# A change to a kernel

A Trainium2 kernel in Tile for eight cores. Each change is traced through the code before it is run; then its result is given, and at the end why.

## The inputs

From the reference program:

~~~python
D_MODEL = 1024
BATCH = 1
SEQ = 512
DEPTH = 1
CHUNK = 64
POOL_WINDOWS = (2, 4, 8, 16)
N_POOL_GROUPS = len(POOL_WINDOWS)
POOL_WIDTH = D_MODEL // 2
POOL_GROUP_DIM = POOL_WIDTH // N_POOL_GROUPS
SSM_HEAD_DIM = 64
SSM_WIDTH = 3 * D_MODEL // 2
SSM_HEADS = SSM_WIDTH // SSM_HEAD_DIM
SSM_GROUPS = 4
SSM_STATE = 128
CONV_WIDTH = 4
MIX_WIDTH = POOL_WIDTH + SSM_WIDTH
CONV_CHANNELS = SSM_WIDTH + 2 * SSM_GROUPS * SSM_STATE
IN_PROJ_WIDTH = POOL_WIDTH + SSM_WIDTH + CONV_CHANNELS + SSM_HEADS
D_FF = 2816
FFN_RES_WEIGHT = 0.5
N_SUBLAYERS = 3
NORM_EPS = 1e-5
kernel_name = "hybrid_pool_ssd_macaron_adaln_block"
_first_inputs = setup_float32
~~~

The reference program's inputs, by name, type and shape, before any split over the cores:

~~~text
x: bfloat16 [1, 512, 1024]
c: bfloat16 [1, 1024]
w_ada: bfloat16 [1, 1024, 9216]
b_ada: bfloat16 [1, 9216]
norm_g: bfloat16 [1, 3, 1024]
ffn1_in: bfloat16 [1, 1024, 5632]
ffn1_out: bfloat16 [1, 2816, 1024]
w_in: bfloat16 [1, 1024, 4632]
w_pool: bfloat16 [1, 4, 128, 128]
pool_scale: bfloat16 [1, 512]
conv_w: bfloat16 [1, 4, 2560]
conv_b: bfloat16 [1, 2560]
dt_bias: bfloat16 [1, 24]
a_log: bfloat16 [1, 24]
d_skip: bfloat16 [1, 24]
ssm_norm_g: bfloat16 [1, 1536]
w_out: bfloat16 [1, 2048, 1024]
ffn2_in: bfloat16 [1, 1024, 5632]
ffn2_out: bfloat16 [1, 2816, 1024]
final_g: bfloat16 [1024]
~~~

## The kernel

This version passes the check below. Parts that the changes do not touch are left out, as marked.

~~~python
import ml_dtypes
import numpy as np
import concourse.bass as bass
import concourse.tile as tile
from concourse import mybir
BF, F32 = mybir.dt.bfloat16, mybir.dt.float32
AF = mybir.ActivationFunctionType
ALU = mybir.AluOpType
AX = mybir.AxisListType
CORE8 = ("core_a", "core_b", "hbm")
GROUPS = [list(range(8))]
EPS = 1e-5
NH = 2
T = 256
J = 32
def input_shard_spec():
    return {
        "c": (None, CORE8),
        "w_ada": (None, CORE8, None),
        "ffn1_out": (None, CORE8, None),
        "ffn2_out": (None, CORE8, None),
        "w_pool": (None, ("core_a", "core_b"), None, "hbm"),
# ... lines 23 to 30 left out
    ident = np.eye(128, dtype=np.float32)
# ... lines 32 to 42 left out
        bands.append(np.concatenate([first, rest, prev], axis=1))
# ... lines 44 to 49 left out
def kernel(tc, ins, outs):
# ... lines 51 to 59 left out
    with ExitStack() as es:
        pool = es.enter_context(tc.sbuf_pool(name="sbuf", bufs=1))
        work = es.enter_context(tc.sbuf_pool(name="work", bufs=2))
        psum = es.enter_context(tc.psum_pool(name="psum", bufs=8))
        def pt(shape, dt, name):
            return pool.tile(shape, dt, name=name)
        def ps(dt=F32, cols=512):
            return psum.tile([128, cols], dt, name="ps", tag="ps")
        def bk(v):
            return v.unsqueeze(2).to_broadcast([128, 8, J])
        def bj(v):
            return v.unsqueeze(1).to_broadcast([128, 8, J])
        def b3(v, n):
            return v.unsqueeze(2).to_broadcast([128, 3, n])
        crow = pt([1, 128], BF, "crow")
        ADA_N = [16, 8, 24, 24]
        ADA_B = [0, 16, 24, 48]
        wa = [pt([128, 128 * n], BF, f"wa{i}") for i, n in enumerate(ADA_N)]
        x_sb = [pt([128, 2, 1024], BF, f"x{h}") for h in range(NH)]
        x_own = pt([64, 1024], BF, "x_own")
        rowsA = pt([104, 128], BF, "rowsA")
# ... lines 81 to 88 left out
        wtm = pt([128, 8, 387], BF, "wtm")
        wpool = pt([128, 64], BF, "wpool")
        wo = pt([128, 2, 1024], BF, "wo")
        w2, w2o = w1, w1o
        ident, upper, lower, ones, forbid = (tabs[:, a, :] for a in range(5))
        ada_r = [pt([128, 8, n], F32, f"ada_r{i}") for i, n in enumerate(ADA_N)]
        rs_r = [[pt([128, 8, T], BF, f"rs{s}{h}") for h in range(NH)] for s in range(2)] + [None]
        ag_r = [[pt([128, 8 * J, 8], BF, f"ag{s}{h}") for h in range(NH)] for s in range(2)]
        ss_r = [pt([128, 8, 2], F32, f"ss{h}") for h in range(NH)]
        LAST = [(0, 0, 32), (1, 0, 16), (1, 16, 16)]
        rs_r[2] = [pt([128, 8, 8 * n], BF, f"rs2{i}") for i, (_, _, n) in enumerate(LAST)]
        fin_r = [pt([4 * n, 8, 256], BF, f"fin{i}") for i, (_, _, n) in enumerate(LAST)]
        bufs = ada_r + sum(rs_r, []) + sum(ag_r, []) + ss_r + fin_r
        es.enter_context(tc.manual_schedule())
        cc = es.enter_context(tc.collective(replica_groups=GROUPS, shared_outs=[b[:] for b in bufs], sems=len(bufs)))
        sem_of = {id(b): s for b, s in zip(bufs, cc.sems)}
        def gather(dst, src, pattern="R p f -> S p R f", view=None):
            n = cc.remote_dma_broadcast_einops(dst[:] if view is None else view, src, remote_sem=sem_of[id(dst)], repeat=pattern)
            cc.wait_inc(sem_of[id(dst)], n, acquire=[dst[:]])
        def alltoall(dst, src):
            n = cc.remote_dma_broadcast_einops(dst[:], src, remote_sem=sem_of[id(dst)], rearrange="R p S f -> S p R f")
            cc.wait_inc(sem_of[id(dst)], n, acquire=[dst[:]])
        queue = []
        WINDOW = 4
        def sync_dep(inst, on, why):
            tc.add_manual_dep(inst.ins, on.ins.name, mybir.DependencyInfo(mybir.DependencyClass.Sync, mybir.DependencyReason.DATA), reason=why)
        def load(dst, src, behind=None, window=None):
            window = window or WINDOW
            i = nc.sync.dma_start(out=dst, in_=src)
            if behind is not None:
                sync_dep(i, behind, "load gate")
            elif len(queue) >= window:
                sync_dep(i, queue[-window], "load window")
            queue.append(i)
        w_ada = ins["w_ada"][0]
        def load_ada(i, parts, behind=None):
            n = 128 * ADA_N[i] // parts
            for q in range(parts):
                load(wa[i][:, q * n:q * n + n], w_ada[:, 128 * ADA_B[i] + q * n:128 * ADA_B[i] + q * n + n], behind)
                behind = None
        def load_x(h):
            load(x_sb[h][:], ins["x"][0, T * h:T * h + T, :].rearrange("(a p) d -> p a d", a=2))
        def load_ffn_in(dst, src, windows=(WINDOW,) * 8, pause=0, between=None):
            f = src[0].rearrange("(k p) (g f) -> p k g f", p=128, g=2)
            for i, (k, window) in enumerate(zip((0, 4, 1, 5, 2, 6, 3, 7), windows)):
                if between and i == pause:
                    between()
                load(dst[:, k, :].rearrange("p (g f) -> p g f", g=2), f[:, k, :, bass.ds(sp * 352, 352)], window=window)
        def load_ffn_out(dst, src):
            for k in range(2):
                load(dst[:, k, :], src[0, 128 * k:128 * k + 128, :])
            load(dst[0:96, 2, :], src[0, 256:352, :])
        wi = ins["w_in"][0].rearrange("(k p) f -> p k f", p=128)
        sg = sp // 2
        def load_w_in(dst, off, n, step):
            for k in range(0, 8, step):
                load(dst[:, k:k + step, :], wi[:, k:k + step, bass.ds(off, n)])
        def small_loads1():
            nc.gpsimd.dma_start(out=rowsA[0:72, :], in_=ins["b_ada"][0].rearrange("(m p) -> m p", p=128))
            nc.gpsimd.dma_start(out=rowsA[72:96, :], in_=ins["norm_g"][0].rearrange("s (m p) -> (s m) p", p=128))
            nc.gpsimd.dma_start(out=rowsA[96:104, :], in_=ins["final_g"].rearrange("(m p) -> m p", p=128))
            nc.gpsimd.dma_start(out=rowsB[20:21, :], in_=ins["ssm_norm_g"][:, 0:128])
            nc.gpsimd.dma_start(out=rowsB[21:22, 0:64], in_=ins["ssm_norm_g"][:, 128:192])
            nc.gpsimd.dma_start(out=rowsB[21:22, 64:128], in_=ins["pool_scale"][:, :])
        def small_loads2():
            cw, cb = ins["conv_w"][0], ins["conv_b"]
            xs0 = gp * 192
            bg = (gp // 2) * 128
            chan = [(xs0, 128), (xs0 + 128, 64), (bg + 1536, 128), (bg + 2048, 128)]
            for i, (o, n) in enumerate(chan):
                nc.gpsimd.dma_start(out=rowsB[4 * i:4 * i + 4, 0:n], in_=cw[:, bass.ds(o, n)])
                nc.gpsimd.dma_start(out=rowsB[16 + i:17 + i, 0:n], in_=cb[:, bass.ds(o, n)])
        def small_loads3():
            for i, nm in enumerate(("dt_bias", "a_log", "d_skip")):
                nc.gpsimd.dma_start(out=small[:, i, :], in_=ins[nm][:, :].to_broadcast([128, 3]))
            nc.gpsimd.dma_start(out=sel[:], in_=t_pair[bass.ds(gp, 1), :, :].rearrange("o p a -> (o p) a"))
            nc.gpsimd.dma_start(out=bands[:], in_=t_bands[bass.ds(gp // 2, 1), :, :].rearrange("o p (a b) -> (o p) a b", a=3))
# ... lines 166 to 176 left out
        WINDOW = 3
# ... lines 178 to 187 left out
        def late_loads(behind):
            wout = ins["w_out"][0]
            load(wo[:, 0, :], wout[bass.ds(sp * 192 + 512, 128), :], behind)
            load(wo[0:64, 1, :], wout[bass.ds(sp * 192 + 640, 64), :])
            load(wo[64:128, 1, :], wout[bass.ds(sp * 64, 64), :])
            load_ada(3, 3)
            load_ffn_in(w2, ins["ffn2_in"])
            load_ffn_out(w2o, ins["ffn2_out"])
        warm = pt([128, 512], BF, "warm")
        unit = pt([1, 1], BF, "unit")
        nc.vector.memset(unit[:], 1.0)
        nc.vector.memset(warm[:], 0.0)
        def spin(n):
            pw = psum.tile([128, 512], F32, name="ps", tag="ps")
            for _ in range(n):
                nc.tensor.matmul(pw[:, :], warm[:, 0:128], warm[:], start=True, stop=True)
        nc.scalar.preload_act_table(AF.Silu)
        csil = pt([128, 1], BF, "csil")
        spin(5)
        pc = psum.tile([128, 512], F32, name="ps", tag="ps")
        nc.tensor.matmul(pc[:, 0:1], crow[:, :], unit[:, :], start=True, stop=True)
        spin(3)
        modv = pt([128, 72], F32, "modv")
        gs = pt([128, 3, 8], F32, "gs")
        hgate = pt([128, 3, 8], F32, "hgate")
        cols = pt([128, 128], F32, "cols")
        def ada_send(i, copy=nc.scalar.copy):
            n = ADA_N[i]
            p = ps()
            for m in range(n):
                nc.tensor.matmul(p[:, m:m + 1], wa[i][:, m * 128:m * 128 + 128], csil[:], start=True, stop=True)
            part = work.tile([128, n], F32, name="part", tag=f"part{i}", bufs=1)
            copy(part[:], p[:, 0:n])
            gather(ada_r[i], part[:])
        def ada_recv(i):
            n, base = ADA_N[i], ADA_B[i]
            red = work.tile([128, n], F32, name="red", tag=f"red{i}", bufs=1)
            nc.vector.tensor_reduce(red[:], ada_r[i][:].rearrange("p r n -> p n r"), axis=AX.X, op=ALU.add)
            nc.vector.tensor_tensor(modv[:, base:base + n], red[:], cols[:, base:base + n], op=ALU.add)
        def shift(s, k):
            return modv[:, 24 * s + k:24 * s + k + 1]
        def make_gs(s):
            nc.vector.scalar_tensor_tensor(gs[:, s, :], modv[:, 24 * s + 8:24 * s + 16], 1.0, cols[:, 72 + 8 * s:80 + 8 * s], op0=ALU.add, op1=ALU.mult)
        def make_gate(s, f):
            nc.vector.tensor_scalar(hgate[:, s, :], modv[:, 24 * s + 16:24 * s + 24], f, None, op0=ALU.mult)
        def cols_a():
            p = ps(BF, 128)
            nc.tensor.transpose(p[:, 0:104], rowsA[:, :], ident[0:104, 0:104])
            nc.vector.tensor_copy(cols[:, 0:104], p[:, 0:104])
        def cols_b():
            p = ps(BF, 128)
            nc.tensor.transpose(p[:, 0:22], rowsB[:, :], ident[0:22, 0:22])
            nc.vector.tensor_copy(cols[:, 104:126], p[:, 0:22])
        def rsqrt_steps(src, count, n, res):
            v, y, e, r = (work.tile([128, n], F32, name=f"rs_{m}", tag=f"rs_{m}{n}") for m in "vyer")
            nc.vector.tensor_scalar(v[:], src, 64.0 / 9.0 / count, EPS * 64.0 / 9.0, op0=ALU.mult, op1=ALU.add)
            yield
            nc.vector.tensor_scalar(y[:].bitcast(mybir.dt.int32), v[:].bitcast(mybir.dt.int32), -0.5, 1597463007.0, op0=ALU.mult, op1=ALU.add)
            yield
            nc.vector.tensor_tensor(e[:], y[:], y[:], op=ALU.mult)
            yield
            nc.vector.tensor_tensor(e[:], e[:], v[:], op=ALU.mult)
            yield
            nc.vector.scalar_tensor_tensor(r[:], e[:], -10.0 / 3.0, e[:], op0=ALU.add, op1=ALU.mult)
            yield
            nc.vector.scalar_tensor_tensor(r[:], r[:], 5.0, y[:], op0=ALU.add, op1=ALU.mult)
            res.append(r)
        def rsqrt_of_mean(src, count, n):
            res = []
            for _ in rsqrt_steps(src, count, n, res):
                pass
            return res[0]
        hT1 = pt([128, 8, 2 * T], BF, "hT1")
        def norm1_pre(h):
            ssq = work.tile([128, 2], F32, name="ssq")
            xn = x_sb[h]
            junk = [hT1[:, 4 * a:4 * a + 4, T * h:T * h + T] for a in range(2)]
            xv = [xn[:, a, :].rearrange("p (k t) -> p k t", k=4) for a in range(2)]
            nc.scalar.activation(junk[0], xv[0], AF.Square, accum_out=ssq[:, 0:1])
            nc.vector.scalar_tensor_tensor(junk[1], xv[1], 1.0, xv[1], op0=ALU.mult, op1=ALU.mult, accum_out=ssq[:, 1:2])
            yield
            rstd = rsqrt_of_mean(ssq[:], 1024, 2)
            for a in range(2):
                yield
                nc.vector.tensor_scalar(xn[:, a, :], x_sb[h][:, a, :], rstd[:, a:a + 1], None, op0=ALU.mult)
        def norm1_t(h):
            xn = x_sb[h]
            banks = []
            for kk in range(2):
                p = psum.tile([128, 4, T], BF, name="ps", tag="ps")
                banks.append(p)
                for k4 in range(4):
                    k = 4 * kk + k4
                    for a in range(2):
                        nc.tensor.transpose(p[:, k4, a * 128:a * 128 + 128], xn[:, a, k * 128:k * 128 + 128], ident)
            return banks
        KORD = [0, 4, 1, 5, 2, 6, 3, 7]
        def norm1_evict(h, banks):
            for k in KORD:
                dst, src = hT1[:, k, T * h:T * h + T], banks[k // 4][:, k % 4, :]
                if k < 4:
                    nc.vector.tensor_scalar(dst, src, gs[:, 0, k:k + 1], shift(0, k), op0=ALU.mult, op1=ALU.add)
                else:
                    nc.scalar.activation(dst, src, AF.Identity, bias=shift(0, k), scale=gs[:, 0, k:k + 1])
                    yield
        MJ = [128, 128, 96]
        def swish_mul(u, j, pa, pb):
            m = MJ[j]
            sa = work.tile([128, T], F32, name="sa", bufs=3)
            nc.scalar.activation(sa[0:m, :], pa[0:m, 0:T], AF.Silu)
            nc.vector.tensor_tensor(u[0:m, j, :], sa[0:m, :], pb[0:m, 0:T], op=ALU.mult)
        def ffn_in_kouter(w, rhs, u):
            pa, pb = [ps() for _ in range(3)], [ps() for _ in range(3)]
            def mm(i, j):
                k = KORD[i]
                for dst, off in ((pa[j], 0), (pb[j], 352)):
                    nc.tensor.matmul(dst[0:MJ[j], 0:T], w[:, k, off + 128 * j:off + 128 * j + MJ[j]], rhs(k), start=i == 0, stop=i == 7)
            for i in range(6):
                for j in range(3):
                    mm(i, j)
                    yield
            for j in range(3):
                mm(6, j)
                mm(7, j)
                swish_mul(u, j, pa[j], pb[j])
                if j < 2:
                    yield
        def ffn_in(w, rhs, u):
            for j in range(3):
                m = MJ[j]
                pa, pb = ps(), ps()
                for dst, off in ((pa, 0), (pb, 352)):
                    for k in range(8):
                        nc.tensor.matmul(dst[0:m, 0:T], w[:, k, off + 128 * j:off + 128 * j + m], rhs(k), start=k == 0, stop=k == 7)
                        if k == 3:
                            yield
                    if off:
                        swish_mul(u, j, pa, pb)
                    yield
        def out_proj(s, h, ktiles, j0=0, nj=J):
            ys = work.tile([128, 8, 8, nj], BF, name="ys", tag=f"ys{nj}", bufs=2)
            nk = len(ktiles)
            for d0 in range(0, 8, 4):
                p = [ps() for _ in range(4)]
                def mm(d, i):
                    w, act = ktiles[i]
                    rhs = act.rearrange("p (s j) -> p s j", s=8)[:, :, j0:j0 + nj]
                    nc.tensor.matmul(p[d][:, 0:8 * nj], w[:, (d0 + d) * 128:(d0 + d) * 128 + 128], rhs, start=i == 0, stop=i == nk - 1)
                for i in range(nk - 1):
                    for d in range(4):
                        mm(d, i)
                for d in range(4):
                    mm(d, nk - 1)
                    dst, src, scale = ys[:, :, d0 + d, :], p[d][:, 0:8 * nj].rearrange("p (s j) -> p s j", s=8), hgate[:, s, d0 + d:d0 + d + 1]
                    if d % 2 == 0:
                        nc.vector.tensor_scalar(dst, src, scale, None, op0=ALU.mult)
                    else:
                        nc.scalar.activation(dst, src, AF.Copy, scale=scale)
                if d0 == 4:
                    alltoall(rs_r[s][h + (j0 > 0)], ys[:].rearrange("p s d j -> p s (d j)"))
                yield
        xT = [pt([128, 8, J], F32, f"xT{h}") for h in range(NH)]
        def own_xT():
            p = psum.tile([128, 8, 64], BF, name="ps", tag="ps")
            for k in range(8):
                nc.tensor.transpose(p[:, k, :], x_own[:, k * 128:k * 128 + 128], ident[0:64, 0:64])
            for h in range(NH):
                nc.vector.tensor_copy(xT[h][:], p[:, :, 32 * h:32 * h + 32])
        last_add = [None]
        def reduce_norm(src, x, nj, res, fine):
            p = ps()
            for r in range(8):
                nc.tensor.matmul(p[:, 0:8 * nj], ident, src[:, r, :], start=r == 0, stop=r == 7)
            last_add[0] = nc.vector.tensor_tensor(x, x, p[:, 0:8 * nj].rearrange("p (k j) -> p k j", k=8), op=ALU.add)
            sq = work.tile([128, 8, nj], BF, name="sq", tag=f"sq{nj}")
            nc.scalar.activation(sq[:], x, AF.Square)
            yield
            q = ps()
            for k in range(8):
                nc.tensor.matmul(q[:, 0:nj], ones, sq[:, k, :], start=k == 0, stop=k == 7)
            for _ in rsqrt_steps(q[:, 0:nj], 1024, nj, res):
                if fine:
                    yield
        def norm_gather(s, h, fine=False):
            res = []
            rn = reduce_norm(rs_r[s][h], xT[h][:], J, res, fine)
            next(rn)
            yield
            xg = work.tile([128, 8, J], F32, name="xg")
            nc.gpsimd.tensor_tensor(xg[:], xT[h][:], bk(gs[:, s + 1, :]), op=ALU.mult)
            yield from rn
            if fine:
                yield
            rstd = res[0]
            t1 = work.tile([128, 8, J], F32, name="t1")
            nc.vector.tensor_tensor(t1[:], xg[:], bj(rstd[:]), op=ALU.mult)
            if fine:
                yield
            hs = work.tile([128, J, 8], BF, name="hs", bufs=2)
            sh = modv[:, 24 * (s + 1):24 * (s + 1) + 8]
            nc.vector.tensor_tensor(hs[:].rearrange("p j k -> p k j"), t1[:], bk(sh), op=ALU.add)
            dst = ag_r[s][h]
            gather(dst, hs[:].rearrange("p j k -> p (j k)"), view=dst[:].rearrange("p (r j) k -> p r (j k)", r=8))
            yield
        conv_d = pt([128, 4, 4, 128], BF, "conv_d")
        smallf = pt([128, 3, 3], F32, "smallf")
# ... lines 394 to 396 left out
        CM = [(256, 128), (384, 64), (0, 128), (128, 128)]
# ... lines 398 to 404 left out
        neg_half = pt([128, 2], F32, "neg_half")
        yT = [pt([128, 2, T], BF, f"yT{h}") for h in range(NH)]
        def conv_diagonals(*which):
            for i in which:
                for tp in range(4):
                    nc.gpsimd.tensor_scalar(conv_d[:, i, tp, :], ident, cols[:, 104 + 4 * i + tp:105 + 4 * i + tp], 0.0, op0=ALU.mult, op1=ALU.add)
        def clear():
            nc.gpsimd.memset(dsk[:], 0.0)
            nc.gpsimd.memset(dsk_full[:], 0.0)
            nc.gpsimd.memset(neg_half[:], -0.5)
            for z in zf:
                nc.gpsimd.memset(z[:], 0.0)
            for i in range(4):
                nc.gpsimd.memset(cu[i][:, 0:3], 0.0)
        def mixer_consts():
            nc.vector.tensor_copy(smallf[:], small[:])
            for hd in range(3):
                q0 = 64 * (hd % 2)
                nc.vector.tensor_scalar(dsk[q0:q0 + 64, 64 * hd:64 * hd + 64], ident[q0:q0 + 64, q0:q0 + 64], smallf[q0:q0 + 64, 2, hd:hd + 1], 0.0, op0=ALU.mult, op1=ALU.add)
            for hd in range(2):
                q0 = 64 * hd
                nc.vector.tensor_scalar(dsk_full[q0:q0 + 64, q0:q0 + 64], ident[q0:q0 + 64, q0:q0 + 64], smallf[q0:q0 + 64, 2, hd:hd + 1], 0.0, op0=ALU.mult, op1=ALU.add)
        zf = [pt([128, 4 * (8 * n + 1)], BF, f"zf{i}") for i, (_, _, n) in enumerate(LAST)]
        keep = {0: {}, 1: {}}
        def mix_tm(h):
            hh = ag_r[0][h]
            dtr = keep[h]["dtr"] = work.tile([128, 2, 3], F32, name="dtr")
            for c in range(2):
                p = ps()
                for k in range(8):
                    nc.tensor.matmul(p[:, 0:323], hh[:, 128 * c:128 * c + 128, k], wtm[:, k, 0:323], start=k == 0, stop=k == 7)
                nc.vector.tensor_tensor(dtr[:, c, :], p[:, 128:131], smallf[:, 0, :], op=ALU.add)
                keep[h]["zcopy"] = nc.vector.tensor_copy(zu[:, 2 * h + c, :], p[:, 0:323])
                yield
        def exp_table():
            nc.scalar.preload_act_table_set("natural_log_exp_and_others")
        def make_negA():
            nc.scalar.activation(negA[:], smallf[:, 1, :], AF.Exp)
            nc.vector.tensor_scalar(negA[:], negA[:], -1.0, None, op0=ALU.mult)
        def mix_dt(h):
            d2 = keep[h]["dtr"][:].rearrange("p c h -> p (c h)")
            ab = work.tile([128, 6], F32, name="ab")
            nc.vector.scalar_tensor_tensor(ab[:], d2, -1.0, d2, op0=ALU.mult, op1=ALU.min)
            nc.scalar.activation(ab[:], ab[:], AF.Exp)
            nc.scalar.activation(ab[:], ab[:], AF.Ln, bias=1.0)
            yield
            dtv = work.tile([128, 6], F32, name="dtv")
            nc.vector.scalar_tensor_tensor(dtv[:], d2, 0.0, ab[:], op0=ALU.max, op1=ALU.add)
            av = work.tile([128, 2, 3], F32, name="av")
            nc.vector.tensor_tensor(av[:], dtv[:].rearrange("p (c h) -> p c h", c=2), negA[:].unsqueeze(1).to_broadcast([128, 2, 3]), op=ALU.mult)
            hl = work.tile([128, 2, 6], BF, name="hl")
            a6 = av[:].rearrange("p c h -> p (c h)")
            nc.vector.tensor_copy(hl[:, 0, :], a6)
            nc.vector.tensor_tensor(hl[:, 1, :], a6, hl[:, 0, :], op=ALU.subtract)
            yield
            eseg = work.tile([128, 2, 3, 128], BF, name="eseg")
            ee = work.tile([128, 3, 2, 3], F32, name="ee")
            keep[h].update(dtv=dtv, ee=ee, eseg=eseg)
            q = ps()
            for m, mat in enumerate((upper, lower, ones)):
                for l in range(2):
                    nc.tensor.matmul(q[:, 6 * m:6 * m + 6], mat, hl[:, l, :], start=l == 0, stop=l == 1)
            ncs = work.tile([128, 6], F32, name="ncs")
            nc.vector.tensor_scalar(ncs[:], q[:, 0:6], -1.0, None, op0=ALU.mult)
            for c in range(2):
                p = ps()
                nc.tensor.matmul(p[:, 0:384], ident, forbid.unsqueeze(1).to_broadcast([128, 3, 128]), start=True, stop=False, skip_group_check=True)
                for hd in range(3):
                    for l in range(2):
                        nc.tensor.matmul(p[:, 128 * hd:128 * hd + 128], hl[:, l, 3 * c + hd:3 * c + hd + 1].to_broadcast([128, 128]), upper, start=False, stop=hd == 2 and l == 1, skip_group_check=True)
                for hd in range(3):
                    nc.scalar.activation(eseg[:, c, hd, :], p[:, 128 * hd:128 * hd + 128], AF.Exp, bias=ncs[:, 3 * c + hd:3 * c + hd + 1])
            nc.scalar.activation(ee[:].rearrange("p a c h -> p (a c h)"), q[:, 0:18], AF.Exp)
        def mix_cm(h, order):
            hh = ag_r[0][h]
            qs = {}
            def mm(i):
                o, n = CM[i]
                p = ps()
                for k in range(8):
                    nc.tensor.matmul(p[0:n, 0:T], wcm[:, k, o:o + n], hh[:, :, k], start=k == 0, stop=k == 7)
                nc.vector.tensor_copy(cu[i][0:n, 3 + T * h:3 + T * h + T], p[0:n, 0:T])
            def conv(i):
                n = CM[i][1]
                qs[i] = ps()
                q = qs[i][0:n, 0:T]
                for tp in range(4):
                    nc.tensor.matmul(q, conv_d[0:n, i, tp, 0:n], cu[i][0:n, T * h + tp:T * h + tp + T], start=tp == 0, stop=tp == 3)
            keep[h]["qs"] = qs
            for what, i in ((o[0], int(o[1])) for o in order.split()):
                (mm if what == "m" else conv)(i)
                yield
        def silu_table():
            nc.scalar.preload_act_table(AF.Silu)
        def silu(h, *which):
            qs = keep[h]["qs"]
            for i in which:
                n = CM[i][1]
                nc.scalar.activation(cx[i][0:n, T * h:T * h + T], qs[i][0:n, 0:T], AF.Silu, bias=cols[0:n, 120 + i:121 + i])
        def gates(h):
            nc.scalar.activation(gz[:, 2 * h:2 * h + 2, :], zu[:, 2 * h:2 * h + 2, 131:323], AF.Silu)
        def pool_branch(h):
            pp = ps()
            for c in range(2):
                ch = 2 * h + c
                nc.tensor.matmul(pp[:, 128 * c:128 * c + 128], zu[:, ch, 0:128], bands[:, 0 if ch == 0 else 1, :], start=True, stop=ch == 0)
                if ch > 0:
                    nc.tensor.matmul(pp[:, 128 * c:128 * c + 128], zu[:, ch - 1, 0:128], bands[:, 2, :], start=False, stop=True)
            pl = work.tile([128, T], BF, name="pl")
            nc.scalar.copy(pl[:], pp[:, 0:T])
            yield
            pm = ps()
            nc.tensor.matmul(pm[64:128, 0:T], wpool[:], pl[:], start=True, stop=True)
            nc.vector.tensor_scalar(yT[h][64:128, 1, :], pm[64:128, 0:T], cols[64:128, 125:126], None, op0=ALU.mult)
        def ssd(h):
            dtv, ee, eseg = (keep[h][n] for n in ("dtv", "ee", "eseg"))
            ssq = work.tile([128, 2], F32, name="yssq")
            y2 = keep[h]["y2"] = work.tile([128, 2, 192], F32, name="y2")
            toks = [slice(128 * ch, 128 * ch + 128) for ch in (2 * h, 2 * h + 1)]
            mTs, xds, bts, xdds, yos = {}, {}, {}, {}, {}
            def heads(t):
                return t.rearrange("p (h q) -> p h q", h=3)
            def previous(c):
                po = ps()
                nc.tensor.matmul(po[:, 0:192], cx[3][:, toks[c]], st_b[:, 2 * h + c, :], start=True, stop=True)
                yos[c] = work.tile([128, 3, 64], BF, name="yo")
                nc.vector.tensor_tensor(yos[c][:], heads(po[:, 0:192]), b3(ee[:, 0, c, :], 64), op=ALU.mult)
            def decayed(c):
                nc.gpsimd.tensor_tensor(heads(st_d[:, c, :]), heads(st_f[:]), b3(ee[:, 2, c, :], 64), op=ALU.mult)
            for c in range(2):
                p = ps()
                nc.tensor.matmul(p[:, 0:128], cx[2][:, toks[c]], cx[3][:, toks[c]], start=True, stop=True)
                sm = work.tile([128, 128], BF, name="sm")
                nc.scalar.copy(sm[:], p[:, 0:128])
                mTs[c] = work.tile([128, 3, 128], BF, name="mT")
                nc.vector.tensor_tensor(mTs[c][:], eseg[:, c, :, :], sm[:].unsqueeze(1).to_broadcast([128, 3, 128]), op=ALU.mult)
            for c in range(2):
                if 2 * h + c < 3:
                    pbt = psum.tile([128, 128], BF, name="ps", tag="ps")
                    nc.tensor.transpose(pbt[:], cx[2][:, toks[c]], ident)
                    bts[c] = work.tile([128, 128], BF, name="bt")
# ... lines 546 to 550 left out
            for c in range(2):
                px = psum.tile([128, 192], BF, name="ps", tag="ps")
                nc.tensor.transpose(px[:, 0:128], cx[0][:, toks[c]], ident)
                nc.tensor.transpose(px[:, 128:192], cx[1][0:64, toks[c]], ident[0:64, 0:64])
                xds[c] = work.tile([128, 3, 64], BF, name="xd")
                nc.vector.tensor_tensor(xds[c][:], heads(px[:, 0:192]), b3(dtv[:, 3 * c:3 * c + 3], 64), op=ALU.mult)
                if 2 * h + c < 3:
                    xdds[c] = work.tile([128, 3, 64], BF, name="xdd")
                    nc.gpsimd.tensor_tensor(xdds[c][:], xds[c][:], b3(ee[:, 1, c, :], 64), op=ALU.mult)
            yield
            for c in range(2):
# ... lines 562 to 581 left out
                junk = work.tile([128, 192], BF, name="junky")
# ... lines 583 to 590 left out
        def group_norm(h):
            ms = work.tile([128, 2], F32, name="msy")
            for c in range(2):
                tmp = work.tile([128, 8], F32, name="tmp")
                nc.vector.scalar_tensor_tensor(tmp[:], ss_r[h][:, :, c], 1.0 / 384, sel[:], op0=ALU.mult, op1=ALU.mult, accum_out=ms[:, c:c + 1])
            rstd = work.tile([128, 2], F32, name="rstdy")
            nc.vector.tensor_scalar(ms[:], ms[:], EPS, None, op0=ALU.add)
            nc.gpsimd.tensor_tensor(rstd[:], ms[:], neg_half[:], op=ALU.pow)
            y2 = keep[h]["y2"]
            y3 = work.tile([128, 2, 192], BF, name="y3")
            for c in range(2):
                nc.vector.tensor_scalar(y3[:, c, :], y2[:, c, :], rstd[:, c:c + 1], None, op0=ALU.mult)
            yield
            p, q = (psum.tile([128, T], BF, name="ps", tag="ps") for _ in range(2))
            for c in range(2):
                nc.tensor.transpose(q[0:64, 128 * c:128 * c + 128], y3[:, c, 128:192], ident)
                nc.tensor.transpose(p[:, 128 * c:128 * c + 128], y3[:, c, 0:128], ident)
            nc.vector.tensor_scalar(yT[h][0:64, 1, :], q[0:64, :], cols[0:64, 125:126], None, op0=ALU.mult)
            if h == 0:
                nc.vector.tensor_scalar(yT[h][:, 0, :], p[:], cols[:, 124:125], None, op0=ALU.mult)
            else:
                nc.scalar.activation(yT[h][:, 0, :], p[:], AF.Copy, scale=cols[:, 124:125])
            yield
        def final(i, fine=False):
            h, j0, nj = LAST[i]
            res = []
            x = xT[h][:, :, j0:j0 + nj]
            rn = reduce_norm(rs_r[2][i], x, nj, res, fine)
            next(rn)
            xg = work.tile([128, 8, nj], F32, name="xg", tag=f"xg{nj}")
            nc.gpsimd.tensor_tensor(xg[:], x, cols[:, 96:104].unsqueeze(2).to_broadcast([128, 8, nj]), op=ALU.mult)
            yield
            yield from rn
            if fine:
                yield
            z = zf[i][:].rearrange("p (c x) -> p c x", c=4)[:, :, 0:8 * nj].rearrange("p c (k j e) -> p c k j e", k=2, e=4)[:, :, :, :, 0]
            nc.vector.tensor_tensor(z, xg[:].rearrange("p (c k) j -> p c k j", c=4), res[0][:].unsqueeze(1).unsqueeze(1).to_broadcast([128, 4, 2, nj]), op=ALU.mult)
            yield
            p = ps()
            n = 4 * nj
            for k in range(2):
                for c in range(4):
                    nc.tensor.matmul(p[0:n, 128 * k:128 * k + 128], zf[i][:, (2 * c + k) * n:(2 * c + k) * n + n], ident, start=c == 0, stop=c == 3)
            ot = work.tile([n, 256], BF, name="ot", tag=f"ot{nj}", bufs=2)
            nc.vector.tensor_copy(ot[:], p[0:n, 0:256])
            gather(fin_r[i], ot[:])
            yield
            rows = out[0, T * h:T * h + T, :].rearrange("t d -> (t d)").rearrange("(r x f) -> x r f", r=8, f=256)
            o = nc.sync.dma_start(out=rows[4 * j0:4 * j0 + n], in_=fin_r[i][:])
            if i == 0:
                sync_dep(o, last_add[0], "behind the last exchange")
        def ffn_kt(w, u):
            return [(w[:, 0, :], u[:, 0, :]), (w[:, 1, :], u[:, 1, :]), (w[0:96, 2, :], u[0:96, 2, :])]
        def mix_kt(h):
            return [(wo[:, 1, :], yT[h][:, 1, :]), (wo[:, 0, :], yT[h][:, 0, :])]
        def new_u():
            return work.tile([128, 3, T], BF, name="u", bufs=2)
        def step(g, n=1):
            for _ in range(n):
                next(g, None)
        def run(g):
            for _ in g:
                pass
# ... lines 654 to 683 left out
        run(norm1_evict(1, norm1_t(1)))
        run(g)
        g = ffn_in_kouter(w1, lambda k: hT1[:, k, T:2 * T], u1)
        x00 = norm_gather(0, 0, True)
        step(g, 6)
        ada_send(2)
        cols_b()
# ... lines 691 to 693 left out
        step(g, 2)
        step(x00)
        ada_recv(2)
        make_gs(1)
        make_gate(1, 1.0)
        step(g, 6)
        step(x00, 6)
        step(g, 2)
        step(x00)
        run(g)
        run(x00)
        conv_diagonals(2, 3)
        exp_table()
        make_negA()
        run(out_proj(0, 1, ffn_kt(w1o, u1)))
        conv_diagonals(0, 1)
        tm0, dt0, cm0, pb0, x01 = mix_tm(0), mix_dt(0), mix_cm(0, "m2 m3 c2 m0 c3 m1 c0 c1"), pool_branch(0), norm_gather(0, 1, True)
        run(tm0)
        late_loads(keep[0]["zcopy"])
        step(dt0)
        step(cm0)
        step(dt0)
        step(x01)
        run(dt0)
        silu_table()
        step(cm0)
        step(x01, 8)
        run(x01)
        step(cm0, 2)
        silu(0, 2)
        step(cm0, 2)
        silu(0, 3)
        s0, tm1, cm1, pb1, gn0 = ssd(0), mix_tm(1), mix_cm(1, "m2 m3 c2 c3 m0 m1 c0 c1"), pool_branch(1), group_norm(0)
        step(s0)
        step(cm0)
        silu(0, 0)
        run(cm0)
        silu(0, 1)
        step(pb0)
        gates(0)
        exp_table()
# ... lines 735 to 756 left out
        ada_recv(3)
        make_gs(2)
        make_gate(2, 0.5)
        s1, x10, gn1 = ssd(1), norm_gather(1, 0, True), group_norm(1)
        step(cm1)
        step(s1)
        step(cm1, 2)
        silu(1, 0)
        step(pb1)
        run(pb1)
        step(x10)
        run(cm1)
        silu(1, 1)
        gates(1)
        step(x10, 3)
        step(s1)
        run(x10)
        run(s1)
        spin(6)
        step(gn1)
        v0, v1 = new_u(), new_u()
        g = ffn_in(w2, lambda k: ag_r[1][0][:, :, k], v0)
        x11 = norm_gather(1, 1)
        step(g, 3)
        step(gn1)
        run(gn1)
        step(g)
        run(out_proj(1, 1, mix_kt(1)))
        step(g, 4)
        step(x11)
        step(g, 2)
        step(x11)
        run(g)
        run(out_proj(2, 0, ffn_kt(w2o, v0)))
        g = ffn_in(w2, lambda k: ag_r[1][1][:, :, k], v1)
        f0, f1, f2 = final(0), final(1, True), final(2, True)
        step(g, 6)
        step(f0)
        step(g, 2)
        step(f0)
        run(g)
        step(f0)
        run(out_proj(2, 1, ffn_kt(w2o, v1), 0, 16))
        run(out_proj(2, 1, ffn_kt(w2o, v1), 16, 16))
        spin(6)
        step(f1)
        step(f2)
        run(f0)
        for _ in range(8):
            step(f1)
            step(f2)
        step(f1)
        spin(1)
        step(f2)
        run(f1)
        run(f2)
~~~

## The check

Each version is built for the chip and then run in the instruction-level simulator with its race detector on. The run must end, and the outputs must be finite and agree with the reference within bounds. A version can fail by a data race, a semaphore race, a deadlock, NaN or inf, wrong values, a read of memory that it has not written, or a refusal by the build. The simulator fills memory that was never written with NaN and refuses most reads of bytes that still belong to an earlier tile. Tile gives a tile its slot at its first write; tiles of one tag take their slots in the order in which the code first writes them, while other ready work may be reordered; a deadlock over slots is found when the kernel is built.

## Change 1, to the kernel above

~~~diff
--- before.py
+++ after.py
@@ -89,6 +89,7 @@
         wtm = pt([128, 8, 387], BF, "wtm")
         wpool = pt([128, 64], BF, "wpool")
         wo = pt([128, 2, 1024], BF, "wo")
+        bias2 = pt([128, 6], F32, "bias2")
         w2, w2o = w1, w1o
         ident, upper, lower, ones, forbid = (tabs[:, a, :] for a in range(5))
         ada_r = [pt([128, 8, n], F32, f"ada_r{i}") for i, n in enumerate(ADA_N)]
@@ -98,7 +99,8 @@
         LAST = [(0, 0, 32), (1, 0, 16), (1, 16, 16)]
         rs_r[2] = [pt([128, 8, 8 * n], BF, f"rs2{i}") for i, (_, _, n) in enumerate(LAST)]
         fin_r = [pt([4 * n, 8, 256], BF, f"fin{i}") for i, (_, _, n) in enumerate(LAST)]
-        bufs = ada_r + sum(rs_r, []) + sum(ag_r, []) + ss_r + fin_r
+        rr = [pt([128, 8, J], F32, f"rr{h}") for h in range(NH)]
+        bufs = rr + ada_r + sum(rs_r, []) + sum(ag_r, []) + ss_r + fin_r
         es.enter_context(tc.manual_schedule())
         cc = es.enter_context(tc.collective(replica_groups=GROUPS, shared_outs=[b[:] for b in bufs], sems=len(bufs)))
         sem_of = {id(b): s for b, s in zip(bufs, cc.sems)}
@@ -195,7 +197,11 @@
             load_ffn_out(w2o, ins["ffn2_out"])
         warm = pt([128, 512], BF, "warm")
         unit = pt([1, 1], BF, "unit")
+        eps_hl = pt([1, 2, J], BF, "eps_hl")
         nc.vector.memset(unit[:], 1.0)
+        eps_hi = float(ml_dtypes.bfloat16(1024 * EPS))
+        nc.vector.memset(eps_hl[:, 0, :], eps_hi)
+        nc.vector.memset(eps_hl[:, 1, :], 1024 * EPS - eps_hi)
         nc.vector.memset(warm[:], 0.0)
         def spin(n):
             pw = psum.tile([128, 512], F32, name="ps", tag="ps")
@@ -233,30 +239,24 @@
         def cols_a():
             p = ps(BF, 128)
             nc.tensor.transpose(p[:, 0:104], rowsA[:, :], ident[0:104, 0:104])
-            nc.vector.tensor_copy(cols[:, 0:104], p[:, 0:104])
+            nc.vector.tensor_copy(cols[:, 0:72], p[:, 0:72])
+            nc.vector.tensor_scalar(cols[:, 72:104], p[:, 72:104], 12.0, None, op0=ALU.mult)
         def cols_b():
             p = ps(BF, 128)
             nc.tensor.transpose(p[:, 0:22], rowsB[:, :], ident[0:22, 0:22])
             nc.vector.tensor_copy(cols[:, 104:126], p[:, 0:22])
-        def rsqrt_steps(src, count, n, res):
-            v, y, e, r = (work.tile([128, n], F32, name=f"rs_{m}", tag=f"rs_{m}{n}") for m in "vyer")
-            nc.vector.tensor_scalar(v[:], src, 64.0 / 9.0 / count, EPS * 64.0 / 9.0, op0=ALU.mult, op1=ALU.add)
-            yield
-            nc.vector.tensor_scalar(y[:].bitcast(mybir.dt.int32), v[:].bitcast(mybir.dt.int32), -0.5, 1597463007.0, op0=ALU.mult, op1=ALU.add)
+        def rsqrt_steps(v, m, n, res):
+            y, e, r = (work.tile([m, n], F32, name=f"rs_{a}", tag=f"rs_{a}{m}_{n}") for a in "yer")
+            nc.vector.tensor_scalar(y[:].bitcast(mybir.dt.int32), v.bitcast(mybir.dt.int32), -0.5, 1597463007.0, op0=ALU.mult, op1=ALU.add)
             yield
             nc.vector.tensor_tensor(e[:], y[:], y[:], op=ALU.mult)
             yield
-            nc.vector.tensor_tensor(e[:], e[:], v[:], op=ALU.mult)
+            nc.vector.tensor_tensor(e[:], e[:], v, op=ALU.mult)
             yield
             nc.vector.scalar_tensor_tensor(r[:], e[:], -10.0 / 3.0, e[:], op0=ALU.add, op1=ALU.mult)
             yield
             nc.vector.scalar_tensor_tensor(r[:], r[:], 5.0, y[:], op0=ALU.add, op1=ALU.mult)
             res.append(r)
-        def rsqrt_of_mean(src, count, n):
-            res = []
-            for _ in rsqrt_steps(src, count, n, res):
-                pass
-            return res[0]
         hT1 = pt([128, 8, 2 * T], BF, "hT1")
         def norm1_pre(h):
             ssq = work.tile([128, 2], F32, name="ssq")
@@ -266,7 +266,11 @@
             nc.scalar.activation(junk[0], xv[0], AF.Square, accum_out=ssq[:, 0:1])
             nc.vector.scalar_tensor_tensor(junk[1], xv[1], 1.0, xv[1], op0=ALU.mult, op1=ALU.mult, accum_out=ssq[:, 1:2])
             yield
-            rstd = rsqrt_of_mean(ssq[:], 1024, 2)
+            nc.vector.tensor_scalar(ssq[:], ssq[:], 1024 * EPS, None, op0=ALU.add)
+            res = []
+            for _ in rsqrt_steps(ssq[:], 128, 2, res):
+                pass
+            rstd = res[0]
             for a in range(2):
                 yield
                 nc.vector.tensor_scalar(xn[:, a, :], x_sb[h][:, a, :], rstd[:, a:a + 1], None, op0=ALU.mult)
@@ -312,18 +316,36 @@
                 swish_mul(u, j, pa[j], pb[j])
                 if j < 2:
                     yield
-        def ffn_in(w, rhs, u):
+        def ffn_in(w, rhs, u, rinv, bias):
             for j in range(3):
                 m = MJ[j]
-                pa, pb = ps(), ps()
-                for dst, off in ((pa, 0), (pb, 352)):
+                ab = []
+                for off in (0, 352):
+                    p = ps()
                     for k in range(8):
-                        nc.tensor.matmul(dst[0:m, 0:T], w[:, k, off + 128 * j:off + 128 * j + m], rhs(k), start=k == 0, stop=k == 7)
+                        nc.tensor.matmul(p[0:m, 0:T], w[:, k, off + 128 * j:off + 128 * j + m], rhs(k), start=k == 0, stop=k == 7)
                         if k == 3:
                             yield
-                    if off:
-                        swish_mul(u, j, pa, pb)
+                    t = work.tile([128, T], F32, name="t_ab", bufs=3)
+                    nc.vector.tensor_tensor(t[0:m, :], p[0:m, 0:T], rinv[0:m, :], op=ALU.mult)
+                    ab.append(t)
+                    if off == 0:
+                        sa = work.tile([128, T], F32, name="sa", bufs=3)
+                        nc.scalar.activation(sa[0:m, :], t[0:m, :], AF.Silu, bias=bias[0:m, 2 * j:2 * j + 1])
+                    else:
+                        nc.vector.scalar_tensor_tensor(u[0:m, j, :], t[0:m, :], bias[0:m, 2 * j + 1:2 * j + 2], sa[0:m, :], op0=ALU.add, op1=ALU.mult)
                     yield
+        def shift_bias():
+            sh = work.tile([128, 8], BF, name="sh")
+            nc.vector.tensor_copy(sh[:], modv[:, 48:56])
+            p = ps()
+            for j in range(3):
+                m = MJ[j]
+                for g in range(2):
+                    for k in range(8):
+                        nc.tensor.matmul(p[0:m, 2 * j + g:2 * j + g + 1], w2[:, k, 352 * g + 128 * j:352 * g + 128 * j + m], sh[:, k:k + 1], start=k == 0, stop=k == 7)
+            nc.vector.tensor_copy(bias2[:, 0:4], p[:, 0:4])
+            nc.vector.tensor_copy(bias2[0:96, 4:6], p[0:96, 4:6])
         def out_proj(s, h, ktiles, j0=0, nj=J):
             ys = work.tile([128, 8, 8, nj], BF, name="ys", tag=f"ys{nj}", bufs=2)
             nk = len(ktiles)
@@ -354,40 +376,51 @@
             for h in range(NH):
                 nc.vector.tensor_copy(xT[h][:], p[:, :, 32 * h:32 * h + 32])
         last_add = [None]
-        def reduce_norm(src, x, nj, res, fine):
+        def reduce_add(src, x, nj):
             p = ps()
             for r in range(8):
                 nc.tensor.matmul(p[:, 0:8 * nj], ident, src[:, r, :], start=r == 0, stop=r == 7)
             last_add[0] = nc.vector.tensor_tensor(x, x, p[:, 0:8 * nj].rearrange("p (k j) -> p k j", k=8), op=ALU.add)
             sq = work.tile([128, 8, nj], BF, name="sq", tag=f"sq{nj}")
             nc.scalar.activation(sq[:], x, AF.Square)
-            yield
+            return sq
+        def sum_squares(sq, nj):
             q = ps()
+            for l in range(2):
+                nc.tensor.matmul(q[:, 0:nj], ones[0:1, :], eps_hl[:, l, 0:nj], start=l == 0, stop=False)
             for k in range(8):
-                nc.tensor.matmul(q[:, 0:nj], ones, sq[:, k, :], start=k == 0, stop=k == 7)
-            for _ in rsqrt_steps(q[:, 0:nj], 1024, nj, res):
-                if fine:
-                    yield
-        def norm_gather(s, h, fine=False):
+                nc.tensor.matmul(q[:, 0:nj], ones, sq[:, k, :], start=False, stop=k == 7)
+            return q
+        def norm_gather(h):
             res = []
-            rn = reduce_norm(rs_r[s][h], xT[h][:], J, res, fine)
-            next(rn)
-            yield
-            xg = work.tile([128, 8, J], F32, name="xg")
-            nc.gpsimd.tensor_tensor(xg[:], xT[h][:], bk(gs[:, s + 1, :]), op=ALU.mult)
-            yield from rn
-            if fine:
+            sq = reduce_add(rs_r[0][h], xT[h][:], J)
+            yield
+            xg = work.tile([128, 8, J], F32, name="xg", bufs=1)
+            nc.gpsimd.tensor_tensor(xg[:], xT[h][:], bk(gs[:, 1, :]), op=ALU.mult)
+            q = sum_squares(sq, J)
+            for _ in rsqrt_steps(q[:, 0:J], 128, J, res):
                 yield
-            rstd = res[0]
-            t1 = work.tile([128, 8, J], F32, name="t1")
-            nc.vector.tensor_tensor(t1[:], xg[:], bj(rstd[:]), op=ALU.mult)
-            if fine:
+            yield
+            t1 = work.tile([128, 8, J], F32, name="t1", bufs=1)
+            nc.vector.tensor_tensor(t1[:], xg[:], bj(res[0][:]), op=ALU.mult)
+            yield
+            hs = work.tile([128, J, 8], BF, name="hs", bufs=2)
+            nc.vector.tensor_tensor(hs[:].rearrange("p j k -> p k j"), t1[:], bk(modv[:, 24:32]), op=ALU.add)
+            gather_tokens(ag_r[0][h], hs)
+            yield
+        def gather_tokens(dst, hs):
+            gather(dst, hs[:].rearrange("p j k -> p (j k)"), view=dst[:].rearrange("p (r j) k -> p r (j k)", r=8))
+        def scaled_gather(h):
+            res = []
+            sq = reduce_add(rs_r[1][h], xT[h][:], J)
+            hs = work.tile([128, J, 8], BF, name="hs", bufs=2)
+            nc.vector.tensor_tensor(hs[:].rearrange("p j k -> p k j"), xT[h][:], bk(gs[:, 2, :]), op=ALU.mult)
+            gather_tokens(ag_r[1][h], hs)
+            yield
+            q = sum_squares(sq, J)
+            for _ in rsqrt_steps(q[:, 0:J], 128, J, res):
                 yield
-            hs = work.tile([128, J, 8], BF, name="hs", bufs=2)
-            sh = modv[:, 24 * (s + 1):24 * (s + 1) + 8]
-            nc.vector.tensor_tensor(hs[:].rearrange("p j k -> p k j"), t1[:], bk(sh), op=ALU.add)
-            dst = ag_r[s][h]
-            gather(dst, hs[:].rearrange("p j k -> p (j k)"), view=dst[:].rearrange("p (r j) k -> p r (j k)", r=8))
+            gather(rr[h], res[0][:])
             yield
         conv_d = pt([128, 4, 4, 128], BF, "conv_d")
         smallf = pt([128, 3, 3], F32, "smallf")
@@ -416,7 +449,9 @@
                 nc.gpsimd.memset(z[:], 0.0)
             for i in range(4):
                 nc.gpsimd.memset(cu[i][:, 0:3], 0.0)
+        quads = pt([128, J], F32, "quads")
         def mixer_consts():
+            nc.vector.tensor_reduce(quads[:], ident.rearrange("p (j c) -> p j c", c=4), axis=AX.X, op=ALU.add)
             nc.vector.tensor_copy(smallf[:], small[:])
             for hd in range(3):
                 q0 = 64 * (hd % 2)
@@ -510,7 +545,7 @@
                 nc.tensor.matmul(pp[:, 128 * c:128 * c + 128], zu[:, ch, 0:128], bands[:, 0 if ch == 0 else 1, :], start=True, stop=ch == 0)
                 if ch > 0:
                     nc.tensor.matmul(pp[:, 128 * c:128 * c + 128], zu[:, ch - 1, 0:128], bands[:, 2, :], start=False, stop=True)
-            pl = work.tile([128, T], BF, name="pl")
+            pl = work.tile([128, T], BF, name="pl", bufs=1)
             nc.scalar.copy(pl[:], pp[:, 0:T])
             yield
             pm = ps()
@@ -611,28 +646,28 @@
             else:
                 nc.scalar.activation(yT[h][:, 0, :], p[:], AF.Copy, scale=cols[:, 124:125])
             yield
-        def final(i, fine=False):
+        def final(i):
             h, j0, nj = LAST[i]
+            n = 4 * nj
             res = []
             x = xT[h][:, :, j0:j0 + nj]
-            rn = reduce_norm(rs_r[2][i], x, nj, res, fine)
-            next(rn)
-            xg = work.tile([128, 8, nj], F32, name="xg", tag=f"xg{nj}")
-            nc.gpsimd.tensor_tensor(xg[:], x, cols[:, 96:104].unsqueeze(2).to_broadcast([128, 8, nj]), op=ALU.mult)
-            yield
-            yield from rn
-            if fine:
-                yield
+            sq = reduce_add(rs_r[2][i], x, nj)
             z = zf[i][:].rearrange("p (c x) -> p c x", c=4)[:, :, 0:8 * nj].rearrange("p c (k j e) -> p c k j e", k=2, e=4)[:, :, :, :, 0]
-            nc.vector.tensor_tensor(z, xg[:].rearrange("p (c k) j -> p c k j", c=4), res[0][:].unsqueeze(1).unsqueeze(1).to_broadcast([128, 4, 2, nj]), op=ALU.mult)
-            yield
+            nc.vector.tensor_tensor(z, x.rearrange("p (c k) j -> p c k j", c=4), cols[:, 96:104].rearrange("p (c k) -> p c k", c=4).unsqueeze(3).to_broadcast([128, 4, 2, nj]), op=ALU.mult)
+            yield
+            q = sum_squares(sq, nj)
             p = ps()
-            n = 4 * nj
             for k in range(2):
                 for c in range(4):
                     nc.tensor.matmul(p[0:n, 128 * k:128 * k + 128], zf[i][:, (2 * c + k) * n:(2 * c + k) * n + n], ident, start=c == 0, stop=c == 3)
+            v = work.tile([n, 1], F32, name="v", tag=f"v{nj}")
+            own = work.tile([n, nj], F32, name="own", tag=f"own{nj}")
+            nc.vector.scalar_tensor_tensor(own[:], q[0:n, 0:nj], 1.0, quads[0:n, 0:nj], op0=ALU.mult, op1=ALU.mult, accum_out=v[:])
+            yield
+            for _ in rsqrt_steps(v[:], n, 1, res):
+                yield
             ot = work.tile([n, 256], BF, name="ot", tag=f"ot{nj}", bufs=2)
-            nc.vector.tensor_copy(ot[:], p[0:n, 0:256])
+            nc.vector.tensor_scalar(ot[:], p[0:n, 0:256], res[0][:], None, op0=ALU.mult)
             gather(fin_r[i], ot[:])
             yield
             rows = out[0, T * h:T * h + T, :].rearrange("t d -> (t d)").rearrange("(r x f) -> x r f", r=8, f=256)
@@ -684,7 +719,7 @@
         run(norm1_evict(1, norm1_t(1)))
         run(g)
         g = ffn_in_kouter(w1, lambda k: hT1[:, k, T:2 * T], u1)
-        x00 = norm_gather(0, 0, True)
+        x00 = norm_gather(0)
         step(g, 6)
         ada_send(2)
         cols_b()
@@ -697,7 +732,7 @@
         make_gs(1)
         make_gate(1, 1.0)
         step(g, 6)
-        step(x00, 6)
+        step(x00, 5)
         step(g, 2)
         step(x00)
         run(g)
@@ -707,7 +742,7 @@
         make_negA()
         run(out_proj(0, 1, ffn_kt(w1o, u1)))
         conv_diagonals(0, 1)
-        tm0, dt0, cm0, pb0, x01 = mix_tm(0), mix_dt(0), mix_cm(0, "m2 m3 c2 m0 c3 m1 c0 c1"), pool_branch(0), norm_gather(0, 1, True)
+        tm0, dt0, cm0, pb0, x01 = mix_tm(0), mix_dt(0), mix_cm(0, "m2 m3 c2 m0 c3 m1 c0 c1"), pool_branch(0), norm_gather(1)
         run(tm0)
         late_loads(keep[0]["zcopy"])
         step(dt0)
@@ -717,7 +752,7 @@
         run(dt0)
         silu_table()
         step(cm0)
-        step(x01, 8)
+        step(x01, 7)
         run(x01)
         step(cm0, 2)
         silu(0, 2)
@@ -757,7 +792,7 @@
         ada_recv(3)
         make_gs(2)
         make_gate(2, 0.5)
-        s1, x10, gn1 = ssd(1), norm_gather(1, 0, True), group_norm(1)
+        s1, x10, gn1 = ssd(1), scaled_gather(0), group_norm(1)
         step(cm1)
         step(s1)
         step(cm1, 2)
@@ -768,45 +803,44 @@
         run(cm1)
         silu(1, 1)
         gates(1)
-        step(x10, 3)
+        step(s1)
+        step(x10, 2)
         step(s1)
         run(x10)
         run(s1)
-        spin(6)
+        shift_bias()
+        spin(4)
+        v0, v1 = new_u(), new_u()
+        g = ffn_in(w2, lambda k: ag_r[1][0][:, :, k], v0, rr[0][:].rearrange("p r j -> p (r j)"), bias2)
+        x11 = scaled_gather(1)
+        step(g)
         step(gn1)
-        v0, v1 = new_u(), new_u()
-        g = ffn_in(w2, lambda k: ag_r[1][0][:, :, k], v0)
-        x11 = norm_gather(1, 1)
-        step(g, 3)
+        step(g)
         step(gn1)
         run(gn1)
         step(g)
         run(out_proj(1, 1, mix_kt(1)))
-        step(g, 4)
+        step(g, 7)
         step(x11)
-        step(g, 2)
-        step(x11)
+        step(g)
+        run(x11)
         run(g)
         run(out_proj(2, 0, ffn_kt(w2o, v0)))
-        g = ffn_in(w2, lambda k: ag_r[1][1][:, :, k], v1)
-        f0, f1, f2 = final(0), final(1, True), final(2, True)
-        step(g, 6)
+        g = ffn_in(w2, lambda k: ag_r[1][1][:, :, k], v1, rr[1][:].rearrange("p r j -> p (r j)"), bias2)
+        f0, f1, f2 = final(0), final(1), final(2)
+        step(g, 7)
         step(f0)
-        step(g, 2)
-        step(f0)
+        step(g)
+        step(f0, 7)
         run(g)
-        step(f0)
         run(out_proj(2, 1, ffn_kt(w2o, v1), 0, 16))
         run(out_proj(2, 1, ffn_kt(w2o, v1), 16, 16))
         spin(6)
         step(f1)
         step(f2)
         run(f0)
-        for _ in range(8):
+        for _ in range(7):
             step(f1)
             step(f2)
-        step(f1)
-        spin(1)
-        step(f2)
         run(f1)
         run(f2)
~~~

### Trace

1. The hunks, in order.
 - `bias2` [128,6] F32 is new. `rr[h]` [128,8,32] F32 is added at the head of `bufs`, so 20 shared buffers and semaphores become 22.
 - `eps_hl` [1,2,32] BF gets two memsets.
 - `cols_a` scales columns 72:104 by 12. `rsqrt_steps` loses its `v` tile and takes `(v, m, n, res)`; tags become `rs_y{m}_{n}` and so on.
 - `norm1_pre` adds 1024·EPS in place.
 - `ffn_in` takes `rinv` and `bias`, with tag `t_ab` (3 slots) and one bank at a time. `shift_bias` is new.
 - `reduce_norm` splits into `reduce_add` and `sum_squares`. `norm_gather(h)` has `xg` and `t1` at one slot. `scaled_gather(h)` sends `hs` and then `rr`.
 - `quads` [128,32] is new; `pl` goes to one slot.
 - `final` is rewritten with tags `v{nj}`, `own{nj}`. The driver's step counts and spins change.

2. Scaling. Formerly v = (64/9)(mean+eps), so y ≈ (3/8)·m^-0.5. With e ≈ 1 the factor is 1 − 10/3 + 5 = 8/3, which gives m^-0.5. Now v = sum + 1024·EPS = 1024·m, y ≈ m^-0.5/32, and the result is m^-0.5/12. Does every consumer get the 12?
 - `make_gs` reads `cols[:, 72 + 8 * s:80 + 8 * s]` for all three s, so `gs` carries it, and norm1, `norm_gather` and `scaled_gather` each multiply by `gs` once.
 - `final` uses `cols[:, 96:104]`, also inside 72:104.
 - `group_norm` uses `pow` and columns 124, 125; neither is scaled.
 All consumers agree.

3. The epsilon term. `nc.tensor.matmul(q[:, 0:nj], ones[0:1, :], eps_hl[:, l, 0:nj], start=l == 0, stop=False)` has K=1, M=128, N=nj, like the `crow`/`unit` product. It adds eps_hi + eps_lo = 0.01024 to every row; l=0 starts the group and k=7 stops it, all in one bank. Both halves of `eps_hl` are memset before use.

4. `q` passed as `v`. It is a PSUM fp32 slice bitcast to int32; a 4-byte VectorE read is legal. `nc.vector.tensor_tensor(e[:], e[:], v, op=ALU.mult)` has one PSUM input, within the Trainium skill's PSUM limit of one tensor input per VectorE instruction. The bank now lives until the third arithmetic op.

5. Can that longer life, or an open bank, block the 8 slots?
 - x00: six `ffn_in_kouter` banks are open; calls 2 to 6 run together in `step(x00, 5)`, so `q` is freed with no other bank request between.
 - x10: `step(x10, 2)` stops after e=y·y, then `step(s1)` requests banks while `q` is held; ssd's rest is partly left out. The cm1 banks have been consumed by the silu calls, so seven others can be free.
 - Three `step(g)` calls now precede `run(out_proj(1, 1, ...))`. Call 1 ends at off=0, k=3; call 2 after Silu; call 3 at off=352, k=3. So one bank is open while `out_proj` asks for 4 + 4. The first four are evicted by VectorE and ScalarE with no need of the open bank.
 - Would slots handed out strictly in a ring put the eighth request on the open bank? The printed passing code holds six `kouter` banks while `ada_send(2)`, `cols_b`, x00's `p` and its `q` each take one, four requests for two remaining places. A ring would stop there, and slots are taken from a free pool. With seven free, no cycle forms.

6. Yield counts. The new `rsqrt_steps` yields 4 times. `norm_gather` has 1+4+1+1+1 = 8 yields: x00 is called 1, 5, 1, then run; x01 1, 7, run. `scaled_gather` has 1+4+1 = 6; both instances end by `run`. `ffn_in` has 4 per j, 12 in all; the second half ends by `run(g)`.

7. `final` has yields at z, own, four in rsqrt, and the gather: 7. `step(f0)` plus `step(f0, 7)` is 8 calls, so f0's output DMA is issued before the last out-projections, with `last_add[0]` being f0's own add instead of f2's. Is that a hazard? The dependency points at an earlier instruction, so it is satisfiable. The DMA reads `fin_r[0]` after the gather's `wait_inc(..., acquire=[dst[:]])`; every core emits that gather before its DMA. Only the intended timing is lost, since the later `run(f0)` finds an exhausted generator.

8. `rr` before use. `gather(rr[h], res[0][:])` sends [128,32] fp32 as "R p f -> S p R f" into [128,8,32], matching shapes. `run(x10)` precedes the first `ffn_in`, and `run(x11)` precedes the second. Token order: `rr` flattens as r·32+j, and `ag_r` uses `"p (r j) k -> p r (j k)"`, so column t agrees. Each partition holds the same sum because `ones` broadcasts it. `rr[0]` and `rr[1]` have one semaphore each, met once. VectorE's wait for `rr[0]` follows its own rstd ops, so no core waits before sending.

9. FFN algebra. h = x·gs·rstd + shift, hence W·h = rinv·(W·(x·gs)) + W·shift. `t` is the first term; Silu adds `bias[0:m, 2 * j:2 * j + 1]`; the second half computes (t + bias)·sa. `sh` copies `modv[:, 48:56]`, the shift of s=2, after `ada_recv(3)`. `norm_gather` keeps its shift through `modv[:, 24:32]`.

10. `shift_bias` writes six columns of one bank, each with its own start. The Trainium skill says a starting matmul clears bits, not data; every group is complete before the next begins, so earlier columns keep their values. Rows 96:128 of columns 4 and 5 are not written, and the copy takes only `p[0:96, 4:6]`; j=2 reads `bias[0:96, ...]`. Does w2 hold ffn2_in by then? `late_loads` was emitted earlier, and Tile tracks that write.

11. `final` with nj=32, n=128. z(c,k,j) lies at c·(8nj+1)+k·4nj+4j; the lhsT slice starts at c·8nj+k·4nj, so the value is at row 4j+c. Row m therefore belongs to token m//4. `quads[p, j]` sums identity columns 4j to 4j+3, which is 1 where p//4 = j. The accumulated `own` row is q[m, m//4]: row 0 takes token 0, row 66 token 16, row 127 token 31. For nj=16, n=64 the slice `quads[0:64, 0:16]` is the right corner. `ot` scales row m by the [n,1] result. `accum_out` and `quads` are F32. `quads` is written in `mixer_consts`, whose call is in left-out lines, as the fill of `smallf` is.

12. Slots. f1 and f2 interleave on `rs_*64_1`, `v16`, `own16`, `sq16`, each with two slots for two users. `xg` and `t1` with one slot: x00 ends by `run(x00)` before x01 begins. `pl` with one slot: pb0's second part feeds yT[0], which half 0's mixer out-projection must read; pb1's write comes after. `t_ab` takes two tiles per j, each read within its own step.

13. Space, per partition, at 32-byte granularity. Added: 32 (`bias2`) + 2048 (`rr`) + 128 (`eps_hl`) + 128 (`quads`) + 3072 (`t_ab`) + 64 (`sh`) + 1344 (`rs_*`) + 384 (`own`) + 128 (`v`) = 7328. Removed: 1024 + 1024 (`xg`, `t1`) + 3072 (`xg32`, `xg16`) + 512 (`pl`) + 1792 (`rs_*`) = 7424. Net shrinkage.

14. Weighing. No fault survives. The riskiest new access is `rinv[0:m, :]` on `rr`, closed by the `wait_inc` with `acquire=[dst[:]]` inside `gather`. The remaining doubt is the bank held by x10's `q` across a partly unseen ssd step, and f0's early output DMA, which costs time rather than correctness. The forecast is a pass.

Verdict before the run: it passes the check (chance of passing: 86 in 100).

### Result

The version passed the check.

## Why change 1 passed

A near version read memory that it had not written, or went out of bounds:

~~~text
concourse.bass_interp.WorkerFailure: Worker process crashed during simulation: 1 (exit code 1), 2 (exit code 1), 3 (exit code 1), 4 (exit code 1), 5 (exit code 1), 6 (exit code 1), 7 (exit code 1), 8 (exit code 1)
Worker 1 raised RuntimeError: Attempt to read data for psum tensor ps_1336 (id: 111) accessed memory that's potentially conflicting with
- ps_1214 (line 577, id: 96)
(The other workers' errors are in this exception's `raised`, and on stderr.)
~~~

From that version to this one:

~~~diff
--- before.py
+++ after.py
@@ -345,5 +345,6 @@
                     for k in range(8):
                         nc.tensor.matmul(p[0:m, 2 * j + g:2 * j + g + 1], w2[:, k, 352 * g + 128 * j:352 * g + 128 * j + m], sh[:, k:k + 1], start=k == 0, stop=k == 7)
-            nc.vector.tensor_copy(bias2[:], p[:, 0:6])
+            nc.vector.tensor_copy(bias2[:, 0:4], p[:, 0:4])
+            nc.vector.tensor_copy(bias2[0:96, 4:6], p[0:96, 4:6])
         def out_proj(s, h, ktiles, j0=0, nj=J):
             ys = work.tile([128, 8, 8, nj], BF, name="ys", tag=f"ys{nj}", bufs=2)
~~~

The version holds most narrowly in `shift_bias`. One PSUM tile takes six columns, and for j=2 the matmuls write `p[0:m, ...]` with m = 96, so rows 96 to 127 of columns 4 and 5 are never written under this tile. The passing copy matches that footprint: `p[:, 0:4]` for the two full blocks, and `nc.vector.tensor_copy(bias2[0:96, 4:6], p[0:96, 4:6])` for the short one. Rows 96:128 of `bias2[:, 4:6]` stay unwritten, and `ffn_in` reads only `bias[0:m, ...]` with m = 96 for j=2.

The near version copied `p[:, 0:6]` whole. All eight workers crashed, and the one error printed, worker 1's, is a read of PSUM tensor `ps_1336` potentially conflicting with `ps_1214`: those rows still belonged to an earlier tile of the shared tag `ps`. The message does not name the reading instruction, but the copy is the only line that differs. The rule comes from the check as stated: most reads of bytes that still belong to an earlier tile are refused.

The rest of the change closes too. The factor 1/12 from `rsqrt_steps` meets the 12.0 in columns 72:104, and each `rr[h]` is read only after the count that `acquire=[dst[:]]` ties to it.

On a chip. No chip run of this version is shown, and a pass in the simulator leaves that open.

The trace in hindsight. The forecast was right. Step 10 decided it: it found the unwritten rows 96:128 of columns 4 and 5 and the copy and read that avoid them, though step 14 ranked `rinv` riskier.

Step 13's two `rs_*` figures hold on a recount. New sets are 128_2 (3·2·32 = 192), 128_32 (768), 128_1 and 64_1 (192 each): 1344 holds. Old sets are n = 2, 32 and 16: 4·2·(32+128+64) = 1792 holds too, so the sums 7328 and 7424 stand.

The pass settles step 5's doubt over x10's `q` and the partly unseen ssd, and step 7's over f0's early DMA. Step 11 rested on the unprinted call of `mixer_consts`.

To carry over. When matmuls of unequal height fill columns of one PSUM tile, check that each later copy reads only the rows its columns received, and that readers of the copy stay within them.
